# A change to a kernel

A Trainium2 kernel in raw Bass. Each change is traced through the code before it is run; then its result is given, and at the end why.

## The inputs

From the reference program:

~~~python
D_MODEL = 1024
BATCH = 1
SEQ = 256
DEPTH = 2
CTX_LEN = 256
GRID_W = 64
N_MOD = 9
NORM_EPS = 1e-6
D_FF = 2816
ATTN_HEADS = 8
ATTN_KV_HEADS = 2
ATTN_GROUP = ATTN_HEADS // ATTN_KV_HEADS
ATTN_HEAD_DIM = 128
WINDOW = 128
ATTN_BLOCK = 128
ROPE_THETA = 10000.0
GLA_HEADS = 4
GLA_KEY_DIM = 128
GLA_VALUE_DIM = 256
GLA_GATE_RANK = 16
GLA_GATE_TEMP = 16.0
GLA_CHUNK = 64
ATTN_Q_W = ATTN_HEADS * ATTN_HEAD_DIM
ATTN_KV_W = ATTN_KV_HEADS * ATTN_HEAD_DIM
GLA_K_W = GLA_HEADS * GLA_KEY_DIM
GLA_V_W = GLA_HEADS * GLA_VALUE_DIM
CTX_SIDE_COLS = (ATTN_KV_W, ATTN_KV_W, GLA_K_W, GLA_V_W, GLA_GATE_RANK, GLA_GATE_RANK)
QUERY_SIDE_COLS = (ATTN_Q_W, GLA_K_W, GLA_V_W, D_MODEL, D_MODEL)
N_CTX_SIDE = sum(CTX_SIDE_COLS)
IN_COLS = N_CTX_SIDE + sum(QUERY_SIDE_COLS)
kernel_name = 'hybrid_flow_backbone_block'
_drawn_inputs = setup_inputs
def setup_inputs(seed: int = 0) -> dict:
    key = jax.random.key(seed)
    ks = jax.random.split(key, 24)
    f32 = jnp.float32
    def nrm(k, shape, scale):
        return jax.random.normal(k, shape, f32) * scale
    return {
        'x': nrm(ks[0], (BATCH, SEQ, D_MODEL), 1.0),
        'c': nrm(ks[1], (BATCH, D_MODEL), 1.0),
        'ctx': nrm(ks[2], (BATCH, CTX_LEN, D_MODEL), 1.0),
        'c_ctx': nrm(ks[3], (D_MODEL,), 1.0),
        'w_mod': nrm(ks[4], (DEPTH, D_MODEL, N_MOD * D_MODEL), 0.5 * D_MODEL ** -0.5),
        'b_mod': nrm(ks[5], (DEPTH, N_MOD * D_MODEL), 0.02),
        'norm_w': 1.0 + nrm(ks[6], (DEPTH, 3, D_MODEL), 0.02),
        'ffn1_w13': nrm(ks[7], (DEPTH, D_MODEL, 2 * D_FF), D_MODEL ** -0.5),
        'ffn1_w2': nrm(ks[8], (DEPTH, D_FF, D_MODEL), D_FF ** -0.5),
        'ffn2_w13': nrm(ks[9], (DEPTH, D_MODEL, 2 * D_FF), D_MODEL ** -0.5),
        'ffn2_w2': nrm(ks[10], (DEPTH, D_FF, D_MODEL), D_FF ** -0.5),
        'w_in': nrm(ks[11], (DEPTH, D_MODEL, IN_COLS), D_MODEL ** -0.5),
        'q_norm_w': 1.0 + nrm(ks[12], (DEPTH, ATTN_HEAD_DIM), 0.02),
        'k_norm_w': 1.0 + nrm(ks[13], (DEPTH, ATTN_HEAD_DIM), 0.02),
        'attn_sink': nrm(ks[14], (DEPTH, ATTN_HEADS), 0.5),
        'gla_gate_w_fwd': nrm(ks[15], (DEPTH, GLA_GATE_RANK, GLA_K_W), GLA_GATE_RANK ** -0.5),
        'gla_gate_b_fwd': nrm(ks[16], (DEPTH, GLA_K_W), 0.1),
        'gla_gate_w_bwd': nrm(ks[17], (DEPTH, GLA_GATE_RANK, GLA_K_W), GLA_GATE_RANK ** -0.5),
        'gla_gate_b_bwd': nrm(ks[18], (DEPTH, GLA_K_W), 0.1),
        'gla_norm_w': 1.0 + nrm(ks[19], (DEPTH, GLA_VALUE_DIM), 0.02),
        'w_branch_attn': nrm(ks[20], (DEPTH, ATTN_Q_W, D_MODEL), ATTN_Q_W ** -0.5),
        'w_branch_gla': nrm(ks[21], (DEPTH, GLA_V_W, D_MODEL), GLA_V_W ** -0.5),
        'w_out': nrm(ks[22], (DEPTH, D_MODEL, D_MODEL), D_MODEL ** -0.5),
    }
def setup_inputs(seed=0):
    import zlib
    import numpy as np
    out = dict(_drawn_inputs(seed))
    spreads = {}
    factors = {'norm_w': 6.308,
     'q_norm_w': 8.0,
     'k_norm_w': 8.0,
     'attn_sink': 8.0,
     'gla_gate_w_fwd': 2.927,
     'gla_gate_b_fwd': 8.0,
     'gla_gate_w_bwd': 2.771,
     'gla_gate_b_bwd': 8.0,
     'gla_norm_w': 8.0}
    for name, (base, spread) in spreads.items():
        noise = np.random.default_rng([zlib.crc32(name.encode()), seed]).standard_normal(out[name].shape)
        drawn = base * np.exp(spread * noise) if base else spread * noise
        out[name] = jnp.asarray(drawn.astype(out[name].dtype))
    for name, factor in factors.items():
        out[name] = (out[name] * factor).astype(out[name].dtype)
    return out
~~~

## The kernel

This version passes the check below. Parts that the changes do not touch are left out, as marked.

~~~python
from contextlib import ExitStack
import numpy as np
import concourse.bass as bass
import concourse.mybir as mybir
F32 = mybir.dt.float32
F32R = mybir.dt.float32r
U8 = mybir.dt.uint8
ALU = mybir.AluOpType
ACT = mybir.ActivationFunctionType
AX = mybir.AxisListType
P = 128
D = 1024
LN_EXP = "natural_log_exp_and_others"
KT = D // P
S = 256
T2 = 2 * S
NTB = T2 // P
DEPTH = 2
N_MOD = 9
# ... lines 20 to 26 left out
SCALE = P ** -0.5
# ... lines 28 to 31 left out
UW = 256
UN = KT * UW
COL = dict(ak=0, av=256, gk=512, gv=1024, lr=2048, aq=2080, gq=3104, gr=3616, ga=4640, gg=5664)
LEVELS = [64, 32, 16, 8, 4, 2, 1]
MW = 2048
MOD_Q = 4
MOD_M = 32
MODS = DEPTH * N_MOD
FIRST_MODS = MW // D
MODS_IN_FFN = [(2, 6), (8, 4), (12, 5), (17, 1)]
LAST_MOD = MODS - 1
X_ONLY = N_MOD + 5
def schedule():
    start, n = {}, 0
    def take(name, count):
        nonlocal n
        start[name] = n
        n += count
# ... lines 50 to 61 left out
    return start
START = schedule()
N_UNITS = START["end"]
def mod_pieces(k):
# ... lines 66 to 72 stand in the diff
def mod_ends(k):
    return {f: FIRST_MODS + pieces[-1] // KT for f, pieces in mod_pieces(k).items() if pieces[-1] % KT == KT - 1}
def hybrid_backbone(nc, a, out):
    ctx = ExitStack()
    with ctx:
        def sb(name, shape, dt=F32, stack=ctx):
            return stack.enter_context(nc.sbuf_tensor(name, shape, dt))
        def sem(name):
            return ctx.enter_context(nc.semaphore(name))
        PS = ctx.enter_context(nc.psum_tensor("PS", [P, 8, 512], F32))
        xT = sb("xT", [P, KT, T2])
        hH = sb("hH", [P, KT, T2], F32R)
        hL = sb("hL", [P, KT, T2], F32R)
# ... lines 86 to 88 left out
        mraw = sb("mraw", [P, 2, MW])
        mod = sb("mod", [P, DEPTH * N_MOD * KT, 2])
        bmodT = sb("bmodT", [P, DEPTH * N_MOD * KT])
        nwT = sb("nwT", [P, DEPTH * 3 * KT])
# ... lines 93 to 99 stand in the diff
        ropeC = sb("ropeC", [P, S])
        ropeS = sb("ropeS", [P, S])
        amask = sb("amask", [P, 2, P])
        lmask = sb("lmask", [P, len(LEVELS), P], U8)
# ... lines 104 to 109 left out
        mrow = sb("mrow", [P, MW // MOD_Q])
# ... lines 111 to 115 left out
        with ExitStack() as r:
            xin = sb("xin", [P, NTB, D], stack=r)
# ... lines 118 to 178 left out
        mraw_in = [sem("mraw_in0"), sem("mraw_in1")]
# ... lines 180 to 183 left out
        first_half = sem("first_half")
        first_row = sem("first_row")
        first_t = sem("first_t")
# ... lines 187 to 193 stand in the diff
        cst_zero = sem("cst_zero")
        mod_row = sem("mod_row")
        mod_t = sem("mod_t")
        coefg_ready = sem("coefg_ready")
        mod_done = sem("mod_done")
# ... lines 199 to 315 left out
        def first_buf(kt):
            return (mraw, mfirst_a, mfirst_b, mfirst_b)[kt // 2][:, kt % 2 + (2 if kt // 2 == 3 else 0), :]
# ... lines 318 to 323 left out
        def mod_buf(p):
            return mraw[:, 0, p % 2 * D:(p % 2 + 1) * D]
        gate = mraw[:].rearrange("p a b -> p (a b)").rearrange("p (k t) -> p k t", k=KT)
        GATE_STEPS = [[[(3, 0, KT)], [(4, 0, 4)], [(4, 4, KT)], [(5, 0, 3)], [(5, 3, KT)], [(6, 0, KT)], [(7, 0, KT)], []],
                      [[(3, 0, KT), (4, 0, KT)]] + [[(t, 0, KT)] for t in (5, 6, 7)]]
        LR_SET = [5, 2]
# ... lines 330 to 335 stand in the diff
        FULL = [KT, 0, 6, 0, 0, 0, 0]
        WAIT_C = [None, 4, 6, 4, 4, None]
        def sum_bank(n, c):
# ... lines 339 to 341 left out
        def halves(n):
            cs = range(norm_tokens(n) // S)
            return [(kt, c) for kt in range(FULL[n]) for c in cs] + [(kt, c) for c in cs for kt in range(FULL[n], KT)]
# ... lines 345 to 357 left out
        PAIR_OF = {START[("ffn_in", k)] + f: (f % 2, GROUPS * k + f // 2 + 1) for k in range(2 * DEPTH) for f in range(FT)}
        block = ctx.enter_context(nc.Block())
        @block.sync
        def _(sp):
            sp.dma_start(rows[0:16, 2, :], a["cond_rows"]).then_inc(rows_in, 16)
            sp.dma_start(ident[:], a["c_ident"]).then_inc(ident_in, 16)
            sp.dma_start(xin[:, 0:2, :], a["x"][0].rearrange("(t p) d -> p t d", p=P)).then_inc(x_in, 16)
            sp.dma_start(xin[:, 2:4, :], a["ctx"][0].rearrange("(t p) d -> p t d", p=P)).then_inc(x_in, 16)
            def load(n, view, shape=KT):
                if n >= 2:
                    sp.wait_ge(lo_ready, 2 * n - 2)
                dst = raw[:, n % 2, :].rearrange("p (k c) -> p k c", k=shape)
                sp.dma_start(dst, view).then_inc(raw_in[n % 2], 16)
            def load_pair(n, f, view):
                if n >= 2:
                    sp.wait_ge(lo_ready, 2 * n - 2)
                dst = raw[:, n % 2, :].rearrange("p (k e c) -> p e k c", k=KT, e=2)
                sp.dma_start(dst[:, 0], view[:, :, f * P:(f + 1) * P]).then_inc(raw_in[n % 2], 16)
                sp.dma_start(dst[:, 1], view[:, :, D_FF + f * P:D_FF + (f + 1) * P]).then_inc(gate_in[f % 2], 16)
            def load_first(kt, part):
                src = a["w_mod"][0][kt * P:(kt + 1) * P, 0:MW].rearrange("p (v e c) -> p e v c", v=2, e=2)[:, part]
                sp.dma_start(first_view(kt, part), src).then_inc(mfirst_in[part][kt], 16)
            def load_mod(p):
                (l, j), kt = divmod(FIRST_MODS + p // KT, N_MOD), p % KT
                if p == KT * (MODS_IN_FFN[1][0] - FIRST_MODS):
                    sp.wait_ge(br_done, 2 * KT)
                if p == KT * (LAST_MOD - FIRST_MODS):
                    sp.wait_ge(br_done, 4 * KT)
                if p < 2:
                    sp.wait_ge(mod_mm, p + 1)
                else:
                    sp.wait_ge(mod_acc, 2 * (p - 1))
                sp.dma_start(mod_buf(p), a["w_mod"][l][kt * P:(kt + 1) * P, j * D:(j + 1) * D]).then_inc(mraw_in[p % 2], 16)
            for kt in range(KT):
                load_first(kt, 0)
            for f in range(2):
                load_pair(START[("ffn_in", 0)] + f, f, w13_d[0])
# ... lines 395 to 400 stand in the diff
            def load_gates(l):
                sp.wait_ge(gw_zero, 1)
                if l:
                    sp.wait_ge(lg_done, GH * l)
                sp.dma_start(gw[0:RANK, 0, :], a["gla_gate_w_fwd"][l]).then_inc(gw_in, 16)
                sp.dma_start(gw[RANK:2 * RANK, 1, :], a["gla_gate_w_bwd"][l]).then_inc(gw_in, 16)
            for k in range(2 * DEPTH):
                l = k // 2
                if k % 2 == 1:
                    n = START[("attn_proj", l)]
                    cols = [COL["av"], COL["ak"]] + [COL["aq"] + j * UW for j in range(4)]
                    for j, c in enumerate(cols):
                        load(n + j, win_d[l][:, :, c:c + UW])
                    n = START[("gate_a", l)]
                    for i in range(4):
                        load(n + i, win_d[l][:, :, COL["ga"] + i * UW:COL["ga"] + (i + 1) * UW])
                    load_gates(l)
                    n = START[("gla_proj", l)]
                    def load_in(n, c):
                        load(n, win_d[l][:, :, c:c + UW])
                    sp.wait_ge(lo_ready, 2 * n - 2)
                    sp.dma_start(low_rank(raw, n % 2), win_d[l][:, :, COL["lr"]:COL["lr"] + 2 * RANK]).then_inc(raw_in[n % 2], 16)
# ... lines 423 to 445 left out
                for f in range(FT + 2):
# ... lines 447 to 451 left out
                    if k == 3 and f == 3:
                        sp.wait_ge(m_ready, DEPTH * KT)
                        sp.dma_start(bias_row, a["b_mod"][DEPTH - 1][(N_MOD - 1) * D:N_MOD * D].rearrange("(q c) -> q c", q=4)
                                     .partition_broadcast(P)).then_inc(brow_in, 16)
                    if f >= 2:
                        for p in pieces.get(f if k == 3 else f - 2, ()):
# ... lines 458 to 460 left out
            for b in range(4):
                tok, own = b // 2, slice(b % 2 * 512, (b % 2 + 1) * 512)
                sp.wait_ge(out_ready, b + 1)
                sp.dma_start(out[0][tok * P:(tok + 1) * P, own], xout[:, tok, own]).then_inc(out_in_dram, 16)
            sp.wait_ge(out_in_dram, 16 * 4)
        @block.gpsimd
        def _(pool):
            nc.gpsimd.memset(epsc[:, 0:1], EPS)
# ... lines 469 to 479 stand in the diff
                for d, at in ((0, P - 1), (1, 0)):
                    b = b2[:, d, :].rearrange("p (n m) -> p n m", m=P)
                    ins = nc.gpsimd.tensor_tensor(
                        dq[:, 0, d, :].rearrange("p (n m) -> p n m", m=P),
                        b[:, :, at:at + 1].to_broadcast([P, NTB, P]), b, ALU.subtract)
                ins.then_inc(lv_diff, 1)
                for v, m in enumerate(LEVELS):
# ... lines 487 to 493 left out
                    fm = bv[:, 0, :, 0, m - 1:m].to_broadcast([P, nb, m])
                    bm = bv[:, 1, :, 1, 0:1].to_broadcast([P, nb, m])
# ... lines 496 to 499 left out
            def add_squares(n):
                pool.wait_ge(xn_done, norm_at(n, KT - 1, 0))
                for kt in range(1, ADDED):
# ... lines 503 to 505 left out
                    nc.gpsimd.tensor_tensor(sq[:, 0, S:T2], sq[:, 0, S:T2], sq[:, kt, S:T2], ALU.add).then_inc(sq_add_c, 1)
# ... lines 507 to 513 left out
        def _(act):
# ... lines 515 to 522 left out
            def prep(n, rows=False, only=None):
# ... lines 524 to 528 left out
                for e in range(2) if only is None else (only,):
                    if e and n in PAIR_OF:
                        f, count = PAIR_OF[n]
                        act.wait_ge(gate_in[f], 16 * count)
# ... lines 533 to 542 left out
            def norm(n):
# ... lines 544 to 555 left out
                def log(c):
                    own = slice(c * S, (c + 1) * S)
                    act.wait_ge(ss_done, 2 * n + c + 1)
                    nc.scalar.activation(rstd[:, own], PS[:, sum_bank(n, c), own], ACT.Ln, bias=epsc[:, 0:1], scale=1.0 / D).then_inc(ln_done, 1)
                def root(c):
                    own = slice(c * S, (c + 1) * S)
                    act.wait_ge(ln_done, 2 * n + c + 1)
                    nc.scalar.activation(rstd[:, own], rstd[:, own], ACT.Exp, scale=-0.5).then_inc(rstd_done, 1)
                def high(kt, c):
                    own = slice(c * S, (c + 1) * S)
                    shift = mod[:, (N_MOD * l + 3 * j) * KT + kt, c:c + 1]
                    if n == 0:
                        act.wait_ge(xn_done, first_at(kt, c))
                        nc.scalar.copy(hH[:, kt, own], sq[:, kt, own]).then_inc(h_hi, 1)
                        return
                    act.wait_ge(xn_done, norm_at(n, kt, c))
                    nc.scalar.activation(hH[:, kt, own], sq[:, kt, own], ACT.Identity, bias=shift).then_inc(h_hi, 1)
# ... lines 573 to 595 left out
                if n:
                    prep(second, only=0)
                    for kt in range(WAIT_C[n] + 1, KT):
                        square(n, kt, 1)
                    prep(second, only=1)
                    log(1)
# ... lines 602 to 607 stand in the diff
                n = START[("ffn_in", k)]
                for i in range(GROUPS):
# ... lines 610 to 615 stand in the diff
                    nc.scalar.activation(sg[:, 0, 0:T], PS[:, 0, 0:T], ACT.Silu).then_inc(silu_done, 1)
                    prep(u + 2, rows=i == GROUPS - 1)
# ... lines 618 to 623 stand in the diff
                    nc.scalar.copy(hidH[:, 2 * i:2 * i + 2, 0:T], sg[:, :, 0:T]).then_inc(hid_hi, 1)
                n = START[("ffn_out", k)]
                for g in range(GROUPS):
# ... lines 627 to 629 left out
            def attn_proj(l):
                n = START[("attn_proj", l)]
                act.wait_ge(half_done, 2 * (n + 1))
                for b in (0, 2):
                    nc.scalar.copy(vH[:, b:b + 2, :], PS[:, 2 * b:2 * b + 2, 0:UW]).then_inc(v_hi, 1)
# ... lines 635 to 640 left out
                def rsq(j):
                    for e, (t, T) in enumerate(qk_tiles(l, j)):
# ... lines 643 to 645 left out
                        nc.scalar.activation(qrs[:, e, 0:T], PS[:, 6 + e, 0:T], ACT.Ln, bias=epsc[:, 0:1], scale=1.0 / P).then_inc(qk_ln, 1)
                    for e, (t, T) in enumerate(qk_tiles(l, j)):
                        act.wait_ge(qk_ln, t + 1)
                        nc.scalar.activation(qrs[:, e, 0:T], qrs[:, e, 0:T], ACT.Exp, scale=-0.5).then_inc(qk_rs, 1)
# ... lines 650 to 670 left out
            def gate_copy(l, t, bank):
                T = qtokens(l)
                act.wait_ge(half_done, 2 * START[("gate_a", l)] + t + 1)
                if t == 0:
                    act.wait_ge(mod_sum, sum(MODS_IN_FFN[2 * l]) - FIRST_MODS)
                nc.scalar.copy(gate[:, t, 0:T], PS[:, bank, 0:T]).then_inc(ga_raw, 1)
            def exps(l, i):
# ... lines 678 to 681 left out
                for e in range(2):
                    act.wait_ge(at_nm, 2 * (A0 + i) + e + 1)
                    for g in (2 * e, 2 * e + 1):
                        nc.scalar.activation(prob[:, g, 0:nkb * P], PS[:, g, 0:nkb * P], ACT.Exp, bias=small[:, 8 + g:9 + g],
                                             scale=SCALE, accum_out=small[:, 16 + g:17 + g])
# ... lines 687 to 739 left out
            def decay(l, h):
# ... lines 741 to 748 left out
                nc.scalar.activation(b2[:], b2[:], ACT.Exp, scale=-1.0).then_inc(lg_exp, 1)
                act.wait_ge(lg_exp, q + 1)
                nc.scalar.activation(b2[:], b2[:], ACT.Ln, bias=epsc[:, 1:2]).then_inc(lg_ln, 1)
            def gla_head(l, h, n):
# ... lines 753 to 766 left out
                def level_exp(i):
                    act.wait_ge(lv_diff, 8 * q + i + 1)
                    nc.scalar.activation(level_buf(l, i), level_buf(l, i), ACT.Exp, scale=1.0 / TEMP).then_inc(lv_exp, 1)
# ... lines 770 to 777 left out
                nc.scalar.activation(dq[:, 0, :, :], dq[:, 0, :, :], ACT.Exp, scale=1.0 / TEMP).then_inc(lv_exp, 1)
# ... lines 779 to 781 left out
                nc.scalar.activation(A[:, 0:T], PS[:, 5, 0:T], ACT.Copy, scale=2.0).then_inc(diag_ready, 1)
# ... lines 783 to 804 left out
                nc.scalar.activation(dq[:, 0, :, 0:T], b2[:, :, 0:T], ACT.Exp, scale=1.0 / TEMP).then_inc(lv_exp, 1)
# ... lines 806 to 816 left out
                nc.scalar.activation(small[:, 36:36 + nb], small[:, 32:32 + nb], ACT.Ln, bias=epsc[:, 0:1], scale=1.0 / DV).then_inc(o_ln, 1)
                act.wait_ge(o_ln, q + 1)
                nc.scalar.activation(small[:, 40:40 + nb], small[:, 36:36 + nb], ACT.Exp, scale=-0.5).then_inc(o_rs, 1)
# ... lines 820 to 834 left out
            def gla(l):
# ... lines 836 to 838 left out
                for pr in range(2):
                    for z in range(2):
# ... lines 841 to 852 left out
                        nc.scalar.activation(gkq[:, :, z, 0:T], PS[:, 2 * z:2 * z + 2, 0:T], ACT.Copy,
                                             scale=1.0 if z == 0 else SCALE).then_inc(kq_ready, 1)
# ... lines 855 to 877 left out
        def _(dve):
# ... lines 879 to 886 left out
            nc.vector.tensor_copy(bmodT[:, 0:72], PS[:, 5, 0:72])
            nc.vector.tensor_copy(bmodT[:, 72:144], PS[:, 5, 128:200])
            dve.wait_ge(vec_t, 2)
            nc.vector.tensor_copy(nwT[:], PS[:, 6, 0:48])
            nc.vector.tensor_copy(vecT[:], PS[:, 6, 64:88]).then_inc(vec_ready, 1)
            for kt in range(KT):
# ... lines 893 to 903 stand in the diff
                        ins = nc.vector.tensor_scalar(mod_sums(c), mod_buf(p), by, None, ALU.mult)
                    else:
                        dve.wait_ge(mod_acc, 2 * (p - 1) + c + 1)
                        ins = nc.vector.scalar_tensor_tensor(mod_sums(c), mod_buf(p), by, mod_sums(c), ALU.mult, ALU.add)
                    ins.then_inc(mod_acc, 2 // len(cs))
            def first_rows(part):
                w = MW // MOD_Q // 2
                if part == 0:
                    dve.wait_ge(first_half, KT)
                    nc.vector.tensor_copy(mrow[:, 0:w], PS[:, 4, 0:w]).then_inc(first_row, 1)
                else:
                    dve.wait_ge(mod_mm, KT)
                    nc.vector.tensor_copy(mrow[:, w:2 * w], PS[:, 4, w:2 * w]).then_inc(mod_row, 1)
            def first_columns(part):
                if part == 0:
                    dve.wait_ge(first_t, 1)
                else:
                    dve.wait_ge(mod_t, 1)
                own = [t[:, 0:2 * KT].rearrange("p (q e j) -> p e j q", q=2, e=2)[:, part]
                       for t in (mod[:, :, 0], mod[:, :, 1], bmodT)]
                for c in range(2):
                    ins = nc.vector.tensor_tensor(own[c], PS[:, 5, part * UW:(part + 1) * UW].rearrange(
                        "p (q j z) -> p j q z", j=MOD_Q, z=MOD_M)[:, :, :, c], own[2], ALU.add)
                ins.then_inc(mod_done, 1)
            def first_coefs(part):
                dve.wait_ge(mod_done, part + 1)
                own = slice(part * HALF, (part + 1) * HALF)
                nw = nwT[:, own].unsqueeze(2).to_broadcast([P, HALF, 2])
                nc.vector.scalar_tensor_tensor(coefA[:, own, :], mod[:, KT + part * HALF:KT + (part + 1) * HALF, :], 1.0, nw,
                                               ALU.add, ALU.mult).then_inc(coef_ready, 1)
            def first_scaled(c, k0, k1):
                own = slice(c * S, (c + 1) * S)
# ... lines 936 to 939 left out
            def first_norm(c, part, also=None):
                own = slice(c * S, (c + 1) * S)
                dve.wait_ge(coef_ready, part + 1)
                dve.wait_ge(xr_done, FIRST_SCALED[part][c])
                def whole(kt):
                    nc.vector.tensor_scalar(sq[:, kt, own], sq[:, kt, own], coefA[:, kt, c:c + 1], mod[:, kt, c:c + 1],
                                            ALU.mult, ALU.add).then_inc(xn_done, 1)
                def low(kt):
                    dve.wait_ge(h_hi, first_at(kt, c))
                    nc.vector.tensor_tensor(hL[:, kt, own], sq[:, kt, own], hH[:, kt, own].bitcast(F32), ALU.subtract).then_inc(h_ready, 1)
                for kt in range(part * HALF, (part + 1) * HALF, 2):
                    whole(kt)
                    whole(kt + 1)
                    low(kt)
                    low(kt + 1)
# ... lines 955 to 973 stand in the diff
            first_columns(0)
            first_coefs(0)
            first_norm(0, 0, lambda: prep(0, only=1))
# ... lines 977 to 985 left out
            def modcol(l, j):
                return mod[:, (N_MOD * l + j) * KT:(N_MOD * l + j + 1) * KT, :]
            def norm_coefs(n):
                l, j = divmod(n, 3)
                dve.wait_ge(mod_done, MODS_FOR_NORM[n])
                nw = nwT[:, n * KT:(n + 1) * KT].unsqueeze(2).to_broadcast([P, KT, 2])
                nc.vector.scalar_tensor_tensor(coefA[:], modcol(l, 3 * j + 1), 1.0, nw, ALU.add, ALU.mult).then_inc(coef_ready, 1)
            def norm(n):
# ... lines 994 to 1000 left out
                def low(kt, c):
                    own = slice(c * S, (c + 1) * S)
                    dve.wait_ge(h_hi, norm_at(n, kt, c))
                    nc.vector.scalar_tensor_tensor(hL[:, kt, own], sq[:, kt, own], shift[:, kt, c:c + 1],
                                                   hH[:, kt, own].bitcast(F32), ALU.add, ALU.subtract).then_inc(h_ready, 1)
# ... lines 1006 to 1028 left out
            def gate_coefs(n):
                l, j = divmod(n, 3)
                dve.wait_ge(mod_done, MODS_FOR_GATE[n])
                nc.vector.tensor_scalar(coefG[:], modcol(l, 3 * j + 2), 1.0 if j == 1 else 0.5, None, ALU.mult).then_inc(coefg_ready, 1)
            def residual(n, kt, c):
# ... lines 1034 to 1050 left out
                own = slice(c * S, (c + 1) * S)
                nc.vector.scalar_tensor_tensor(xT[:, kt, own], PS[:, kt, own], coefG[:, kt, c:c + 1], xT[:, kt, own],
                                               ALU.mult, ALU.add).then_inc(x_ready, 1)
            def add_squares(n, kt, c=None):
# ... lines 1055 to 1057 left out
                if at:
                    dve.wait_ge(sq_add, at)
                nc.vector.tensor_tensor(sq[:, 0, a0:a1], sq[:, 0, a0:a1], sq[:, kt, a0:a1], ALU.add).then_inc(sq_add, 1)
            def ffn(k):
# ... lines 1062 to 1071 stand in the diff
                        mod_row_gate()
                for i in range(GROUPS):
                    u, g = n + 2 * i, g0 + i
                    if i:
# ... lines 1076 to 1103 left out
            def attn_proj(l):
# ... lines 1105 to 1117 left out
                def rotate(j):
# ... lines 1119 to 1122 left out
                    for e, (t, T) in enumerate(qk_tiles(l, j)):
                        dve.wait_ge(qk_parts, t + 1)
                        nc.vector.tensor_tensor(qn[:, e, 0:S], qt[:, e, 0, :], qt[:, e, 1, :], ALU.add).then_inc(qk_rot, 1)
# ... lines 1126 to 1147 left out
            def maxima(l, i):
                A0, (kv, qb) = set0[l], SETS[l][i]
                k0, nkb = keys(qb)
                for e in range(2):
                    done, two = 2 * (A0 + i) + e, slice(2 * e, 2 * e + 2)
                    dve.wait_ge(at_score, done + 1)
                    if qb < 2:
                        other = PS[:, two, (1 - qb) * P:(2 - qb) * P]
                        nc.vector.tensor_tensor(other, other, amask[:, qb:qb + 1, :].to_broadcast([P, 2, P]), ALU.add).then_inc(at_masked, 1)
                        dve.wait_ge(at_masked, 2 * masked(l, i) + e + 1)
                    nc.vector.tensor_reduce(small[:, two], PS[:, two, 0:nkb * P], AX.X, ALU.max).then_inc(at_max, 1)
# ... lines 1159 to 1166 left out
            def scale(l, i):
                A0, (kv, qb) = set0[l], SETS[l][i]
                k0, nkb = keys(qb)
                for e in range(2):
                    done, den = 2 * (A0 + i) + e, small[:, 28 + 2 * e:30 + 2 * e]
                    dve.wait_ge(at_exp, done + 1)
                    nc.vector.tensor_tensor(den, small[:, 16 + 2 * e:18 + 2 * e], small[:, 24 + 2 * e:26 + 2 * e], ALU.add).then_inc(at_den, 1)
# ... lines 1174 to 1212 left out
            def branch_g(l):
# ... lines 1214 to 1218 left out
                for t in range(KT):
# ... lines 1220 to 1225 left out
                    nc.vector.tensor_tensor(merged[:, t, 0:T], merged[:, t, 0:T], mpart[:, t % 2, 0:T], ALU.add).then_inc(br_done, 1)
# ... lines 1227 to 1231 left out
            def decay_min(l, h):
                q = GH * l + h
                dve.wait_ge(lg_done, q + 1)
                for d, at in ((0, BIAS_F), (1, BIAS_B)):
                    nc.vector.tensor_scalar(dq[:, 0, d, :], PS[:, 4 + d, :], vecT[:, at + GH * l + h:at + GH * l + h + 1], 0.0,
                                            ALU.add, ALU.min).then_inc(lg_min, 1)
# ... lines 1238 to 1248 left out
            def gla_head(l, h, n):
# ... lines 1250 to 1264 left out
                def state(which):
# ... lines 1266 to 1272 left out
                    nc.vector.scalar_tensor_tensor(st[:, which, :], st[:, which - 1, :], dec[:, d, blk:blk + 1], src,
                                                   ALU.mult, ALU.add).then_inc(st_step, 1)
# ... lines 1275 to 1389 left out
            for l in range(DEPTH):
                if l:
                    norm(3 * l)
                if l == 0:
# ... lines 1394 to 1396 left out
                    nc.vector.tensor_copy(lmask[:], lmask_f[:]).then_inc(lmask_ready, 1)
# ... lines 1398 to 1406 left out
            dve.wait_ge(mod_done, MODS)
            dve.wait_ge(xtok_done, 2)
            for b in range(4):
# ... lines 1410 to 1415 left out
                nc.vector.tensor_tensor(o, o, x_tok[tok][:, q:q + 2, :], ALU.add).then_inc(out_ready, 1)
        @block.tensor
        def _(pe):
            mm = nc.tensor.matmul
# ... lines 1420 to 1425 left out
            def unit_cols(n, bank, rh, rl, T, tiles=2, step=1, between=None):
                wh, wl = weights(n % 2)
                for m in range(tiles):
                    pe.wait_ge(lo_ready, 2 * n + (m if tiles == 2 else 1) + 1)
                    for kt in range(KT):
                        ins = mm3(PS[:, bank + m * step, 0:T], wh[:, kt, m * P:(m + 1) * P], wl[:, kt, m * P:(m + 1) * P],
                                  rh[:, kt, 0:T], rl[:, kt, 0:T], kt == 0, kt == KT - 1)
                        if between and kt % 2 == 1 and kt < KT - 1:
                            between.pop(0)()
                    ins.then_inc(half_done, 3 - tiles)
                    if between and m == 0 and tiles == 2:
                        between.pop(0)()
# ... lines 1438 to 1464 left out
            def first_two(norm, step, bank, way):
                n, cs = next_units(norm)[0], norm_tokens(norm) // S
# ... lines 1467 to 1504 left out
            def unit_rows(n, bank, between=None):
                pe.wait_ge(lo_ready, 2 * n + 2)
                wh, wl = weights(n % 2)
                for b in range(NTB):
# ... lines 1509 to 1514 left out
                    if between and b < NTB - 1:
                        between.pop(0)()
                ins.then_inc(half_done, 2)
                for step in between or ():
                    step()
            def first_piece(kt, part):
                w = MW // MOD_Q // 2
# ... lines 1522 to 1524 left out
                for j in range(MOD_Q):
                    ins = mm(PS[j * MOD_M:(j + 1) * MOD_M, 4, part * w:(part + 1) * w].rearrange("m (v c) -> m v c", v=2), cst[:, kt, :],
                             first_view(kt, part)[:, :, j * P:(j + 1) * P], start=kt == 0, stop=kt == KT - 1)
                ins.then_inc(mod_mm if part else first_half, 1)
            def first_turn(part):
                if part == 0:
                    pe.wait_ge(first_row, 1)
                else:
                    pe.wait_ge(mod_row, 1)
                    pe.wait_ge(mod_done, 1)
                for q in (2 * part, 2 * part + 1):
# ... lines 1536 to 1552 stand in the diff
                for e in range(2):
                    ins = mm(PS[:, 4 + e, :], ones[:], mod_sums(0)[:, e * 512:(e + 1) * 512], start=True, stop=True)
# ... lines 1555 to 1566 stand in the diff
            nc.tensor.transpose(PS[:, 5, 128:200], rows[0:72, 1, :], ident[0:72, 0:72]).then_inc(vec_t, 1)
            nc.tensor.transpose(PS[:, 6, 0:48], rows[0:48, 3, :], ident[0:48, 0:48])
            nc.tensor.transpose(PS[:, 6, 64:88], rows[64:88, 3, :], ident[64:88, 64:88]).then_inc(vec_t, 1)
            nc.tensor.transpose(PS[:, 7, 0:16], rows[0:16, 2, :], ident[0:16, 0:16]).then_inc(vec_t, 1)
# ... lines 1571 to 1573 left out
            for kt in range(KT):
                for t in range(NTB):
                    ins = nc.tensor.transpose(PS[:, kt, t * P:(t + 1) * P], xin[:, t, kt * P:(kt + 1) * P], ident[:])
                ins.then_inc(x_t, 1)
            def sums(n, c, tiles=None):
                own = slice(c * S, (c + 1) * S)
                if n:
                    pe.wait_ge(x_ready, half_at(n, sum_bank(n, c), norm_tokens(n) // S - 1))
                for kt in tiles or (0, KT - 2, KT - 1):
# ... lines 1583 to 1588 left out
                    ins = mm(PS[:, sum_bank(n, c), own], ones[:], sq[:, kt, own], start=kt == 0, stop=kt == KT - 1)
# ... lines 1590 to 1600 left out
            def ffn(k):
                T, g0 = tokens(k), GROUPS * k
                n, ends = START[("ffn_in", k)], mod_ends(k)
                if k == 0:
                    first_units()
                else:
# ... lines 1607 to 1619 stand in the diff
                    wh = WH[:, (n + g) % 2, :].rearrange("p (k c) -> p k c", k=2)
                    wl = WL[:, (n + g) % 2, :].rearrange("p (k c) -> p k c", k=2)
                    return mm3(PS[:, m, a0:a1], wh[:, e, m * P:(m + 1) * P], wl[:, e, m * P:(m + 1) * P],
                               hidH[:, f, a0:a1], hidL[:, f, a0:a1], f == 0, f == FT - 1, a0 > 0)
                def down_rows(g, e, b):
                    f, tok, own = 2 * g + e, slice(b // 2 * P, (b // 2 + 1) * P), slice(b % 2 * 512, (b % 2 + 1) * 512)
                    wh = WH[:, (n + g) % 2, :].rearrange("p (k c) -> p k c", k=2)[:, e, own]
                    wl = WL[:, (n + g) % 2, :].rearrange("p (k c) -> p k c", k=2)[:, e, own]
                    mm(PS[:, 4 + b, :], hidH[:, f, tok], wh, start=f == 0, stop=False)
                    mm(PS[:, 4 + b, :], hidH[:, f, tok], wl, start=False, stop=False)
                    return mm(PS[:, 4 + b, :], hidL[:, f, tok], wh, start=False, stop=f == FT - 1)
                if k == 3:
                    pe.wait_ge(mod_done, MODS)
# ... lines 1633 to 1652 left out
                pe.wait_ge(mod_done, sum(MODS_IN_FFN[k]))
# ... lines 1654 to 1709 left out
            def attn_proj(l):
# ... lines 1711 to 1714 left out
                def qk_sums(j):
                    for e, (t, T) in enumerate(qk_tiles(l, j)):
# ... lines 1717 to 1719 left out
                        mm(PS[:, 6 + e, 0:T], ones[:], qsq[:, e, 0:T], start=True, stop=True).then_inc(qk_ss, 1)
                def swaps(j):
                    for e, (t, T) in enumerate(qk_tiles(l, j)):
                        pe.wait_ge(qk_n, t + 1)
                        mm(PS[:, 2 * (j % 3) + e, 0:S], swap[:], qn[:, e, 0:S], start=True, stop=True).then_inc(qk_swap, 1)
# ... lines 1725 to 1983 left out
def shape_constants():
    p = np.arange(P)
    tok = np.arange(S)
    half, quarter = P // 2, P // 4
    grid_w = 64
    inv_freq = (np.float32(10000.0) ** (-np.arange(0, half, 2, dtype=np.float32) / np.float32(half))).astype(np.float32)
    pos = np.where((p < half)[:, None], (tok // grid_w)[None, :], (tok % grid_w)[None, :]).astype(np.float32)
    angle = (pos * inv_freq[p % quarter][:, None]).astype(np.float32)
    sign = np.where(p % half < quarter, -1.0, 1.0).astype(np.float32)[:, None]
    swap = np.zeros((P, P), np.float32)
    swap[p, np.where(p % half < quarter, p + quarter, p - quarter)] = 1.0
    q, k = p[:, None], p[None, :]
    amask = np.stack([np.where(k <= q, 0.0, -1e30), np.where(k >= q, 0.0, -1e30)], 1).astype(np.float32)
# ... lines 1997 to 2003 stand in the diff
    nc = bacc.Bacc("TRN2", target_bir_lowering=False, num_devices=1, dynamic_dma_scratch_size=1024)
    arrays = {n: np.ascontiguousarray(inputs[n]) for n in _INPUTS}
    arrays["cond_rows"] = np.concatenate([np.asarray(inputs["c"]).reshape(KT, P), np.asarray(inputs["c_ctx"]).reshape(KT, P)])
    arrays.update(shape_constants())
    aps = {n: nc.dram_tensor(f"in_{n}", v.shape, mybir.dt.from_np(v.dtype), kind="ExternalInput").ap() for n, v in arrays.items()}
    out = nc.dram_tensor("out_x", (1, S, D), F32, kind="ExternalOutput").ap()
# ... lines 2010 to 2012 left out
~~~

## The check

Each version is built for the chip and then run in the instruction-level simulator with its race detector on. The run must end, and the outputs must be finite and agree with the reference within bounds. A version can fail by a data race, a semaphore race, a deadlock, NaN or inf, wrong values, a read of memory that it has not written, or a refusal by the build. The simulator fills memory that was never written with NaN and refuses most reads of bytes that still belong to an earlier tile. The race detector takes semaphore waits and drains, with what follows from them, as order. Queue order serves between TensorE's matmuls and transposes, except in the row-tile case below; on another engine it does not order a compute instruction's write after an earlier compute instruction's read, whatever the distance. It also counts as data races, when nothing orders them, two engines on one PSUM bank and 32-partition quadrant, reads included; two matmuls from different row tiles of one tiling mode into one bank and quadrant; and two Pool instructions in which different Q7 cores both read or both write the same 16 partitions, the cores being counted from each operand's start partition. A wait on an engine's compute instruction covers its earlier compute instructions. Most reads of SBUF or PSUM bytes last written under another tensor's name are refused, padding included.

## Change 1, to the kernel above

~~~diff
--- before.py
+++ after.py
@@ -66,7 +66,7 @@
     first, count = MODS_IN_FFN[k]
     pieces, f, p = {}, 3 if count == 1 else 0, KT * (first - FIRST_MODS)
     for i in range(count):
-        for some in ((1,) * KT if count == 1 else (2, 2, 2, 1, 1) if count == 4 else (2, 2, 2, 2) if i < 3 or count == 5 else (3, 3, 2)):
+        for some in ((1,) * KT if count == 1 else (2, 2, 2, 1, 1) if count == 4 else (3, 2, 2, 1) if i < 3 or count == 5 else (4, 3, 1)):
             pieces[f] = range(p, p + some)
             f, p = f + 1, p + some
     return pieces
@@ -93,7 +93,7 @@
         vecT = sb("vecT", [P, 24])
         Q_NORM, K_NORM, BIAS_F, BIAS_B, GLA_NORM = 0, 2, 4, 12, 20
         cst = sb("cst", [P, KT, MOD_M])
-        pick = sb("pick", [P, 2, MOD_M])
+        fold = sb("fold", [P, P])
         ident = sb("ident", [P, P])
         ones = sb("ones", [P, P])
         swap = sb("swap", [P, P])
@@ -187,7 +187,8 @@
         xr_done = sem("xr_done")
         mod_acc = sem("mod_acc")
         mod_sum = sem("mod_sum")
-        pick_ready = sem("pick_ready")
+        fold_in = sem("fold_in")
+        mod_turned = sem("mod_turned")
         x_t = sem("x_t")
         x_ready = sem("x_ready")
         eps_ready = sem("eps_ready")
@@ -330,6 +331,8 @@
         LR_BANK = 2
         def low_rank(t, par):
             return t[:, par, :].rearrange("p (k c) -> p k c", k=KT)[:, :, 0:2 * RANK]
+        def conditions(v):
+            return range(1 if v >= X_ONLY else 2)
         def mod_sums(c):
             return mraw[:, 1, c * D:(c + 1) * D]
         ADDED = 6
@@ -395,6 +398,7 @@
             for kt in range(KT):
                 load_first(kt, 1)
             sp.dma_start(lmask_f[:], a["c_lmask"]).then_inc(lmask_in, 16)
+            sp.dma_start(fold[:], a["c_fold"]).then_inc(fold_in, 16)
             sp.dma_start(negsink[:], a["attn_sink"].rearrange("l h -> (l h)").partition_broadcast(P)).then_inc(sink_in, 16)
             for dst, name in ((swap, "c_swap"), (ropeC, "c_cos"), (ropeS, "c_sin"), (amask, "c_amask")):
                 sp.dma_start(dst[:], a[name]).then_inc(const_in, 16)
@@ -469,11 +473,6 @@
             nc.gpsimd.memset(epsc[:, 1:2], 1.0).then_inc(eps_ready, 1)
             nc.gpsimd.memset(gw[:], 0.0).then_inc(gw_zero, 1)
             nc.gpsimd.memset(cst[:], 0.0).then_inc(cst_zero, 1)
-            nc.gpsimd.memset(pick[:, 0, 0:1], 1.0)
-            nc.gpsimd.memset(pick[:, 0, 1:MOD_M], 0.0)
-            nc.gpsimd.memset(pick[:, 1, 0:1], 0.0)
-            nc.gpsimd.memset(pick[:, 1, 1:2], 1.0)
-            nc.gpsimd.memset(pick[:, 1, 2:MOD_M], 0.0).then_inc(pick_ready, 1)
             def diffs(l, q):
                 T = qtokens(l)
                 pool.wait_ge(b_ready, q + 1)
@@ -602,6 +601,16 @@
                     root(1)
                 for kt in range(KT):
                     high(kt, 1)
+            def mod_first(k, f):
+                for p in mod_pieces(k).get(f, ()):
+                    v = FIRST_MODS + p // KT
+                    if p % KT == 0 and v < LAST_MOD:
+                        act.wait_ge(mraw_in[p % 2], 16 * (p // 2 + 1))
+                        if p:
+                            act.wait_ge(mod_turned, p // KT)
+                        cs = conditions(v)
+                        for c in cs:
+                            nc.scalar.activation(mod_sums(c), mod_buf(p), ACT.Copy, scale=cst[:, 0, c:c + 1]).then_inc(mod_acc, 2 // len(cs))
             def ffn(k):
                 T, g0 = tokens(k), GROUPS * k
                 nc.scalar.preload_act_table(ACT.Silu)
@@ -610,6 +619,7 @@
                     u, g = n + 2 * i, g0 + i
                     if i:
                         prep(u + 1)
+                    mod_first(k, 2 * i)
                     act.wait_ge(half_done, 2 * (u + 1))
                     if g:
                         act.wait_ge(hid_lo, g)
@@ -618,6 +628,7 @@
                     if k == 3 and i in (1, 2):
                         act.wait_ge(out_t, i)
                         nc.scalar.copy(x_tok[i - 1], PS[:, 2 + 2 * i:4 + 2 * i, :].rearrange("p a (b c) -> p (a b) c", b=2)).then_inc(xtok_done, 1)
+                    mod_first(k, 2 * i + 1)
                     act.wait_ge(half_done, 2 * (u + 2))
                     nc.scalar.activation(sg[:, 1, 0:T], PS[:, 1, 0:T], ACT.Silu).then_inc(silu_done, 1)
                     act.wait_ge(gated_b, g + 1)
@@ -893,11 +904,13 @@
                 dve.wait_ge(x_t, kt + 1)
                 nc.vector.tensor_copy(xT[:, kt, :], PS[:, kt, :]).then_inc(x_ready, 2)
             def mod_part(p):
+                if p % KT == 0 and FIRST_MODS + p // KT < LAST_MOD:
+                    return
                 first = p % KT == 0
                 dve.wait_ge(mraw_in[p % 2], 16 * (p // 2 + 1))
-                if first and p:
-                    dve.wait_ge(mod_sum, p // KT)
-                cs = range(1 if FIRST_MODS + p // KT >= X_ONLY else 2)
+                if first:
+                    dve.wait_ge(mod_turned, p // KT)
+                cs = conditions(FIRST_MODS + p // KT)
                 for c in cs:
                     by = cst[:, p % KT, c:c + 1]
                     if first:
@@ -955,19 +968,28 @@
                     if also and kt == part * HALF:
                         also()
             FIRST_SCALED = [[KT, KT + HALF], [2 * KT, 2 * KT]]
-            def mod_rows(v):
-                dve.wait_ge(mod_sum, v - 1)
-                nc.vector.tensor_copy(mrow[:, 0:D // MOD_Q], PS[:, 4, 0:D // MOD_Q]).then_inc(mod_row, 1)
+            def mod_fold(v):
+                n = 32 * len(conditions(v))
+                dve.wait_ge(mod_acc, 2 * KT * (v - 1))
+                if v > FIRST_MODS:
+                    dve.wait_ge(mod_sum, v - FIRST_MODS)
+                nc.vector.tensor_reduce(mrow[:, 0:n], mraw[:, 1, 0:32 * n].rearrange("p (b i) -> p b i", i=32), AX.X, ALU.add,
+                                        apply_transpose=True).then_inc(mod_turned, 1)
             def mod_row_gate():
                 dve.wait_ge(mod_sum, LAST_MOD - 1)
                 dve.wait_ge(brow_in, 16)
                 nc.vector.tensor_tensor(gate_row, PS[:, 4:6, :].rearrange("p a (b c) -> p (a b) c", b=2), bias_row, ALU.add).then_inc(mod_done, 1)
             def mod_columns(v):
-                dve.wait_ge(mod_t, v)
-                nc.vector.tensor_tensor(mod[:, KT * v:KT * (v + 1), :].rearrange("p (j q) c -> p j q c", j=MOD_Q),
-                                        PS[:, 5, 0:UW].rearrange("p (q j z) -> p j q z", j=MOD_Q, z=MOD_M)[:, :, :, 0:2],
-                                        bmodT[:, KT * v:KT * (v + 1)].rearrange("p (j q) -> p j q", j=MOD_Q).unsqueeze(3)
-                                        .to_broadcast([P, MOD_Q, KT // MOD_Q, 2]), ALU.add).then_inc(mod_done, 1)
+                dve.wait_ge(mod_sum, v - 1)
+                own = slice(KT * v, KT * (v + 1))
+                for g in range(P // 32):
+                    lanes = slice(32 * g, 32 * g + 32)
+                    if v >= X_ONLY:
+                        total = PS[lanes, 5, 0:32].rearrange("p (k g) -> p k g", g=4)[:, :, g].unsqueeze(2).to_broadcast([32, KT, 2])
+                    else:
+                        total = PS[lanes, 5, 0:64].rearrange("p (c k g) -> p k c g", c=2, g=4)[:, :, :, g]
+                    ins = nc.vector.tensor_tensor(mod[lanes, own, :], total, bmodT[lanes, own].unsqueeze(2).to_broadcast([32, KT, 2]), ALU.add)
+                ins.then_inc(mod_done, 1)
             first_scaled(0, 0, KT)
             first_rows(0)
             prep(0, only=0)
@@ -1062,10 +1084,10 @@
                 T, g0 = tokens(k), GROUPS * k
                 n, pieces, ends = START[("ffn_in", k)], mod_pieces(k), mod_ends(k)
                 def mods(f):
-                    if f - 1 in ends and k < 3:
-                        mod_rows(ends[f - 1])
                     for p in pieces.get(f, ()):
                         mod_part(p)
+                    if f in ends and k < 3:
+                        mod_fold(ends[f])
                     if f - 1 in ends and k < 3:
                         mod_columns(ends[f - 1])
                     elif f - 1 in ends:
@@ -1536,17 +1558,11 @@
                     ins = nc.tensor.transpose(PS[:, 5, q * P:(q + 1) * P], mrow[:, q * P:(q + 1) * P], ident[:])
                 ins.then_inc(mod_t if part else first_t, 1)
             def mod_total(v):
-                w = D // MOD_Q
-                pe.wait_ge(mod_acc, 2 * KT * (v - 1))
-                pe.wait_ge(mod_row, v - 1)
+                n = 32 * len(conditions(v))
                 if v == FIRST_MODS:
-                    pe.wait_ge(pick_ready, 1)
-                cs = range(1 if v >= X_ONLY else 2)
-                for c in cs:
-                    for j in range(MOD_Q):
-                        ins = mm(PS[j * MOD_M:(j + 1) * MOD_M, 4, 0:w], pick[:, c, :], mod_sums(c)[:, j * w:(j + 1) * w],
-                                 start=c == 0, stop=c == cs[-1])
-                ins.then_inc(mod_sum, 1)
+                    pe.wait_ge(fold_in, 16)
+                pe.wait_ge(mod_turned, v - FIRST_MODS + 1)
+                mm(PS[:, 5, 0:n], fold[:], mrow[:, 0:n], start=True, stop=True).then_inc(mod_sum, 1)
             def mod_total_gate():
                 pe.wait_ge(mod_acc, 2 * KT * (LAST_MOD - 1))
                 pe.wait_ge(xtok_done, 2)
@@ -1555,12 +1571,6 @@
                 ins.then_inc(mod_sum, 1)
             def nothing():
                 pass
-            def mod_turn(v):
-                pe.wait_ge(mod_row, v)
-                pe.wait_ge(mod_done, v)
-                for q in range(D // MOD_Q // P):
-                    ins = nc.tensor.transpose(PS[:, 5, q * P:(q + 1) * P], mrow[:, q * P:(q + 1) * P], ident[:])
-                ins.then_inc(mod_t, 1)
             pe.wait_ge(ident_in, 16)
             pe.wait_ge(rows_in, 16 * 9)
             nc.tensor.transpose(PS[:, 5, 0:72], rows[0:72, 0, :], ident[0:72, 0:72])
@@ -1607,13 +1617,12 @@
                     first_two(ffn_norm(k), lambda u, kt, c, end: cols_step(u, kt, c, end, 2, -2), 3, -2)
                 for f in range(2, FT):
                     pe.wait_ge((gated_a, gated_b)[f % 2], g0 + f // 2)
-                    add_mods, turn_mods = nothing, nothing
+                    steps = [nothing] * 7
                     if f - 1 in ends and k < 3:
-                        add_mods, turn_mods = lambda: mod_total(ends[f - 1]), lambda: mod_turn(ends[f - 1])
+                        steps[5] = lambda: mod_total(ends[f - 1])
                     elif f - 1 in ends:
-                        add_mods = mod_total_gate
-                    unit_cols(n + f, 2 + f % 2, hH, hL, T, step=-2,
-                              between=[nothing, add_mods, nothing, turn_mods] + [nothing] * 3)
+                        steps[1] = mod_total_gate
+                    unit_cols(n + f, 2 + f % 2, hH, hL, T, step=-2, between=steps)
                 n = START[("ffn_out", k)]
                 def down(g, e, m, a0=0, a1=T):
                     f = 2 * g + e
@@ -1997,7 +2006,7 @@
     lmask = np.stack([((q // (2 * m) == k // (2 * m)) & (q // m != k // m)) for m in LEVELS], 1).astype(np.float32)
     return {"c_ident": np.eye(P, dtype=np.float32), "c_ones": np.ones((P, P), np.float32), "c_swap": swap,
             "c_cos": np.cos(angle).astype(np.float32), "c_sin": (np.sin(angle) * sign).astype(np.float32),
-            "c_amask": amask, "c_lmask": lmask}
+            "c_amask": amask, "c_lmask": lmask, "c_fold": (p[:, None] % 32 == p[None, :] % 32).astype(np.float32)}
 def kernel(**inputs):
     import concourse.bacc as bacc
     from concourse.bass_utils import run_bass_kernel_spmd
~~~

### Trace

1. Hunks in order.
- `mod_pieces`: splits become (3,2,2,1) and (4,3,1).
- `pick` [P,2,32] becomes `fold` [P,P], 256 more bytes per partition.
- `pick_ready` goes; `fold_in` and `mod_turned` come.
- `conditions(v)`: one condition from v = 14 on, else two.
- A DMA fills `fold`; the Pool memsets of `pick` go.
- ScalarE gains `mod_first(k, f)`, called at 2i and 2i+1; it writes `mod_sums(c)` and increments `mod_acc`.
- VectorE `mod_part` skips the first piece of each v < 17.
- `mod_rows` becomes `mod_fold` (transposing reduce into `mrow`); `mod_columns` reads PSUM bank 5 by quadrants.
- `mods` folds at `ends[f]`, columns stay one step later.
- TensorE: `mod_total` is one matmul into bank 5; `mod_turn` goes; steps sit at index 5, the gate's at 1.
- Host adds `c_fold`.

2. Piece tables. k=0 has six modulations from v=2: three times four steps, three times three, 21 steps, f = 0..20, ends 3, 7, 11, 14, 17, 20. `mod_columns` then falls at 4, 8, 12, 15, 18, 21, within FT = 22. k=1 keeps five steps each, ends 4, 9, 14, 19; k=2 has ends 3, 7, 11, 15, 19. k=3 runs f = 3..10. Sums: 3+2+2+1 = 8 and 4+3+1 = 8. Every piece is placed.

3. Does the arithmetic give the same numbers? `mod_sums(0)` and `(1)` fill `mraw[:,1,0:2048]`, so n = 64 blocks of 32. Reading `apply_transpose` as a 32x32 transpose before the reduction, `mrow[32g+r, b]` is the sum over the 32 partitions of group g of column 32b+r. `fold` is 1 where p%32 agrees, so the matmul gives, on every partition with residue r, the whole sum of column 32b+r. Column 128k+32g+r needs b = 4k+g, plus 32 for c = 1. The view `"p (c k g) -> p k c g"` with c=2, g=4 takes just that on lanes 32g..32g+31. For v >= 14, n = 32 and `(k g)` is used, broadcast over c. Values close. The Trainium skill does not state the exact operand form of the transposing reduce.

4. Who fills `fold`? `fold_in` reaches 16 from one DMA, and `mod_total(2)` waits 16 before the first matmul, covering later ones on the same queue. Closed.

5. `mrow` and bank 5 reuse. `mod_fold(v)` waits `mod_sum >= v-2` for v > 2, which is the matmul of v-1, `mod_total`'s last read of `mrow`. `mod_total(v)` waits `mod_turned >= v-1`, set by fold v, which VectorE issues after `mod_columns(v-1)`: for v=3, columns(2) at f=4 and fold(3) at f=7. Bank 5 is therefore read out before it is rewritten. For v=2 the earlier reader is `first_columns(1)`; its call is in left-out lines.

6. Does ScalarE overwrite `mraw[:,1]` while TensorE still reads it as the first weights at p=0? ScalarE waits `mraw_in[0] >= 16`, whose load waited only `mod_mm >= 1`. But `norm(0)` precedes with `high(kt, 1)`, waiting on `xn_done` of `first_norm` part 1. That stands behind `coef_ready` 2, `mod_done` 2, `mod_t`, `mod_row` and `mod_mm >= KT`. The chain closes it, provided `norm(0)` is issued ahead of `ffn(0)`; the call is in left-out lines.

7. At p = 8, ScalarE waits `mod_turned >= 1`, fold 2's completion, so the old sums have been read. For p=120 VectorE waits `mod_turned >= 15`: folds 2..16 make 15. The gate's `mod_acc` target is 2*8*16 = 256, and 128 pieces give 256. Totals agree.

8. `mod_acc` now has two incrementing engines. Can VectorE's increments stand in for ScalarE's? For v < 14, ScalarE issues c=0 (+1) then c=1 (+1). VectorE on the next piece runs `dve.wait_ge(mod_acc, 2 * (p - 1) + c + 1)`. Take p=1:
- ScalarE c=0 completes: `mod_acc` = 1.
- VectorE c=0 waits for 1, passes, computes, adds 1: `mod_acc` = 2.
- VectorE c=1 waits for 2.

That 2 can be ScalarE's c=1 increment or VectorE's own c=0 increment. If the latter, VectorE reads `mod_sums(1)` while ScalarE may still be writing it.

9. Is there another wait that forces ScalarE's c=1 first? VectorE also waits `mraw_in[1] >= 16`; that load waited `mod_mm >= 2`, nothing about `mod_acc`. At p=9 the load waited `mod_acc >= 2*8 = 16`, which is the state before ScalarE's piece 8. VectorE c=0 then waits 17, and 18 can again be made as 16 + ScalarE c=0 + VectorE c=0. Between c=0 and c=1 the printed loop has no other wait. Before the change one engine did both pieces and its increments came in one order; now they come from two independent queues. No line closes this.

10. The same ambiguity reaches the DMA queue. `load_mod(2)` waits `mod_acc >= 2` and overwrites `mod_buf(0)`; 2 can be reached with ScalarE's c=1 still reading `mod_buf(0)`. For v = 14 to 16 a single activation adds 2, so the fault does not arise there; it is present for v = 2..13.

11. Deadlock? VectorE at p=1 waits ScalarE's p=0, which needs only the load. ScalarE at f=4 needs fold 2, issued by VectorE at f=3 from earlier pieces. No cycle in the printed lines. `ACT.Copy` with a [P,1] scale is the per-partition form the Trainium skill gives under "ScalarE: Activation LUTs".

12. Ranking: the ambiguous `mod_acc` waits, first met at p=1 of the first ffn, come from the structure and not from timing. The unordered accesses to `mod_sums(1)` and `mod_buf(0)` follow from the same ambiguity, as a data race behind the semaphore race. The forecast is that the run is stopped on `mod_acc`, a wait that different increments can meet.

Verdict before the run: it fails with a semaphore race (chance of passing: 9 in 100).

### Result

The version failed with a semaphore race.

~~~text
SemaphoreRace: SP (I-91) waits for semaphore $144 mod_acc >= 2, which can be met by Activation (I-1300) (incremented it to 1), Activation (I-1301) (incremented it to 2) and also by Activation (I-1300) (incremented it to 1), DVE (I-4056) (incremented it to 3): on hardware the wait may pass after either.
~~~

## Trying a fix

Steps 8 to 10 found it. SP's `mod_acc >= 2` is `load_mod(2)`; Activation I-1300 and I-1301 are `mod_first`'s two conditions, DVE I-4056 is an accumulation of `mod_part`. VectorE must wait for both ScalarE increments before its first one, at every `p % KT == 1`.

~~~diff
--- before.py
+++ after.py
@@ -917,5 +917,5 @@
                         ins = nc.vector.tensor_scalar(mod_sums(c), mod_buf(p), by, None, ALU.mult)
                     else:
-                        dve.wait_ge(mod_acc, 2 * (p - 1) + c + 1)
+                        dve.wait_ge(mod_acc, 2 * p if p % KT == 1 else 2 * (p - 1) + c + 1)
                         ins = nc.vector.scalar_tensor_tensor(mod_sums(c), mod_buf(p), by, mod_sums(c), ALU.mult, ALU.add)
                     ins.then_inc(mod_acc, 2 // len(cs))
~~~

At p=1 VectorE now waits for 2, so its increments follow both of ScalarE's, and SP's wait for 2 is safe. At p=9 the count is 18. ScalarE's later pieces follow a fold that waited for every earlier increment. Totals stay 16 per modulation, and ScalarE needs nothing from the delayed instruction, so no cycle appears. The remaining risk is a hidden fault in the transposing reduce, bank 5 or left-out lines. Chance of passing: 84 in 100.

The patched version passed the check.

The run confirms the cure in the simulator (the patched version was not run on a chip): VectorE's first increment now follows ScalarE's. It gives up the overlap of VectorE's c=0 accumulation with ScalarE's c=1 activation for v = 2 to 13. The cause's "both ScalarE increments" at "every `p % KT == 1`" is too wide: from v = 14 to 16 there is one, of 2, and at p=121 none, since VectorE did p=120 itself. "ScalarE needs nothing from the delayed instruction" holds only for the increments that VectorE waits for: from p=8 on, ScalarE's first pieces wait for a fold that needs the delayed instruction. No cycle follows, since those pieces come after the increments waited for.

## Why change 1 failed

The rule behind the message is that a wait must not be satisfiable by different increments unless those it did not count are ordered after the wait or after the ones it counted. In the kernel before the change VectorE alone incremented this semaphore, in one queue's order, so each count stood for one set of finished pieces.

A chip would be exposed: the code leaves the DMA overwrite of `mod_buf(0)`, and VectorE's c=1 accumulate into `mod_sums(1)`, unordered with ScalarE's c=1 activation, and the Trainium skill's architecture page calls unsynchronised access to the same memory a real hazard. No run shows the damage.

The trace in hindsight. Step 8 decided it with the right sequence at p=1, and step 10 named the `load_mod(2)` wait that the message reports. Step 9's p=9 count holds: 16 before the piece, 17 and 18 waited for, 18 reachable as 16 + 1 + 1. Steps 5 and 6 rested on left-out calls of `first_columns(1)` and `norm(0)`; step 3 rested on a reading of `apply_transpose`. The patched version keeps those lines, so its pass bears out all three in the simulator. The data races that step 12 places behind the semaphore race have the same cause and are gone in the patched version.

To carry over. When part of a chain of increments on one semaphore moves to a second engine, check every wait on it: an increment that the wait did not count, and that can stand in for one it did count, must be ordered after the wait, or after the increments that it counted. One way to get this at a handover is to let the receiving engine wait for all of the other engine's increments before it makes its own first one.
